# A change to a kernel

A Trainium2 kernel in raw Bass. Each change is traced through the code before it is run; then its result is given, and at the end why.

## The inputs

From the reference program:

~~~python
D_MODEL = 1024
BATCH = 1
SEQ = 512
DEPTH = 2
HEAD_DIM = 64
EPS = 1e-6
NEG_INF = -1e30
A_HEADS = 8
A_BRANCHES = ((128, 1), (512, 4), (2048, 16))
T5_BUCKETS = 32
T5_MAX_DIST = 1024
B_HEADS = 8
B_Q_RANK = 768
B_KV_RANK = 256
B_NOPE = 64
B_ROPE = 32
B_V = 64
ROPE_BASE = 10000.0
ATTN_BLOCK = 128
C_GROUPS = 8
C_GROUP_W = 64
C_CHUNK = 128
C_WIDTH = C_GROUPS * C_GROUP_W
D_HEADS = 8
GRID_W = 64
NA_ROWS = 8
NA_COLS = 16
FFN_HIDDEN = -(-8 * D_MODEL // (3 * 256)) * 256
A_WIDTH = A_HEADS * HEAD_DIM
D_WIDTH = D_HEADS * HEAD_DIM
EVEN_IN = 3 * A_WIDTH + B_Q_RANK + B_KV_RANK + B_ROPE
EVEN_MIX = A_WIDTH + B_HEADS * B_V
ODD_IN = 2 * C_WIDTH + 3 * D_WIDTH
ODD_MIX = C_WIDTH + D_WIDTH
N_EVEN = (DEPTH + 1) // 2
N_ODD = DEPTH // 2
DEPTH_2 = 1
HEAD_SIZE = 64
D_RWKV = D_MODEL
N_HEADS_RWKV = D_RWKV // HEAD_SIZE
DECAY_RANK = 64
AAA_RANK = 64
GATE_RANK = 128
VRES_RANK = 32
D_CONV = D_MODEL
CONV_WIDTH = 31
D_FF = 4 * D_MODEL
RMS_EPS = 1e-6
LN_EPS = 1e-5
DEPTH_3 = 1
def setup_inputs(seed=0):
    out = dict(first_inputs(seed))
    for name, value in second_inputs(seed + 1).items():
        if name != "x":
            out[name + "_2"] = value
    for name, value in third_inputs(seed + 2).items():
        if name != "x":
            out[name + "_3"] = value
    return out
def setup_inputs(seed=0):
    import zlib
    import numpy as np
    out = dict(_drawn_inputs(seed))
    spreads = {}
    factors = {'w_decay_up_2': 5.265,
     'k_k_2': 2.712,
     'gn_gain_2': 4.637,
     'gn_bias_2': 8.0,
     'conv_b_2': 8.0,
     'conv_ln_gain_2': 4.426,
     'conv_ln_bias_2': 8.0,
     'rel_bias_3': 6.65,
     'norm_mix_g_3': 3.576,
     'm_conv_w_3': 3.237,
     'm_conv_b_3': 200.0,
     'm_norm_g_3': 27.861,
     'da_lambda_3': 8.0,
     'da_norm_g_3': 25.915,
     'norm_ffn_g_3': 4.461,
     'ffn_conv_b_3': 4.79,
     'norm_ple_g_3': 200.0,
     'w_ple_gate_3': 28.744,
     'norm_final_g_3': 24.369,
     'p_3': 8.0,
     'w_ple_3': 8.0}
    for name, (base, spread) in spreads.items():
        noise = np.random.default_rng([zlib.crc32(name.encode()), seed]).standard_normal(out[name].shape)
        drawn = base * np.exp(spread * noise) if base else spread * noise
        out[name] = __import__('jax').numpy.asarray(drawn.astype(out[name].dtype))
    for name, factor in factors.items():
        out[name] = (out[name] * factor).astype(out[name].dtype)
    return out
~~~

## The kernel

This version passes the check below. Parts that the changes do not touch are left out, as marked.

~~~python
import math
from contextlib import ExitStack
import numpy as np
import concourse.bass as bass
from concourse import mybir
F32 = mybir.dt.float32
F32R = mybir.dt.float32r
ACT = mybir.ActivationFunctionType
ALU = mybir.AluOpType
AX = mybir.AxisListType.X
P = 128
S = 512
ST = S // P
D = 1024
DT = D // P
HD = 64
SLAB = 4096
# ... lines 18 to 23 left out
NEG = -1e30
LCH = 64
# ... lines 26 to 29 left out
    def __init__(self, nc, ctx, name, step=1, credit=8):
        self.sem = ctx.enter_context(nc.semaphore(name))
        self.step, self.credit = step, credit
        self.base = credit * step
    def done(self, n):
        return (n + 1) * self.step + self.base
    def freed(self, n, depth):
        return (n + 1 - depth) * self.step + self.base
    def advance(self, n):
        self.base += n * self.step
# ... lines 40 to 50 left out
def constants():
# ... lines 52 to 57 left out
    out["c_logtimes"] = np.tile(np.where(times > 0, np.log(np.maximum(times, 1)), NEG).astype(f), (8, 1))
    out["c_causal_d"] = np.tile(np.where(d <= 0, 0, NEG).astype(f), (8, 1))
# ... lines 60 to 71 left out
    sq = [i == j, np.ones((P, P), bool), i + j == P - 1, same,
# ... lines 73 to 85 left out
SQ = dict(ident=0, ones=1, flip=2, headones=3)
NTOP = 4
MASK = dict(upper=0, upper_incl=1, lev0=2, lev1=3, lev2=4, lev3=5, lev4=6, lev5=7, lev0t=8, eye=9)
NMASK = 10
# ... lines 90 to 94 left out
VOFF, NVEC = {}, 0
for _n, _k in VECS:
    VOFF[_n] = NVEC
    NVEC += _k
def build(nc, a, out, scratch, stop=None):
# ... lines 100 to 106 stand in the diff
            return ctx.enter_context(nc.sbuf_tensor(name, shape, F32, allow_name_mangling=True))
        def sb_both(ctx, name, shape):
            with nc.sbuf_tensor(name + "_cut", shape, F32R, allow_name_mangling=True) as seen:
                pass
            return sb(ctx, name, shape), seen
        weights_here = [sem("weights_here0", 16), sem("weights_here1", 16)]
        tile_done = sem("tile_done")
        rounded = sem("rounded")
        cut = sem("cut")
        cut_acts = sem("cut_acts")
        act_took = sem("act_took")
        dve_took = sem("dve_took")
# ... lines 119 to 124 stand in the diff
        flipped = sem("flipped")
        rows_stored = sem("rows_stored", 16)
        grid_stored = sem("grid_stored", 16)
        stored = sem("stored", 16)
        squared = sem("squared")
        tail_sq = sem("tail_sq")
        tail_hi = sem("tail_hi")
        tail_sum = sem("tail_sum")
        scaled = sem("scaled")
        early_hi = sem("early_hi")
        summed = sem("summed")
        rooted = sem("rooted")
# ... lines 137 to 149 stand in the diff
        ada_prod = sem("ada_prod")
        ada_sum = sem("ada_sum")
        ada_red = sem("ada_red")
# ... lines 153 to 157 left out
        mq = {n: sem("mq_" + n, 16 if n == "table" else 1) for n in ("table", "sq", "sum", "lo", "stat", "root", "ready", "kpe")}
        gated = sem("gated")
        mp = {n: sem("mp_" + n, 16 if n in ("stored", "rows", "last_rows", "band") else 1) for n in
              ("hi", "lo", "made", "took", "pre", "log", "e4", "stored", "conv", "rows", "last_rows", "band", "bcol_t")}
        en = {n: sem("en_" + n) for n in ("turned", "p_t", "ple", "rounded", "cut", "stat", "root", "scaled", "sg", "sig", "xdone", "sq", "sum", "y", "col", "rcol",
                                          "out_act", "out_dve")}
        mx = {n: sem("mx_" + n, 16 if n in ("spilled", "back") else 1) for n in ("both", "stat", "root", "shaped", "hi", "lo", "rounded", "cut", "act", "dve", "glu", "prod", "own", "zsum", "mean",
                                          "centered", "sq", "sqsum", "var", "scaled", "silu", "xr", "lo_in", "partsum", "spilled", "lo_act", "back")}
        rk = {n: sem("rk_" + n) for n in ("kk", "k2", "rks", "keysq", "keysum", "ss", "rn", "made", "spread", "bonsum", "bon", "ba", "ba_took",
                                          "ab", "ab_sb", "yinit", "ka", "mk_took", "tr", "tr_sb", "c", "p", "p_sb", "yy", "y", "w", "w_sb",
                                          "u", "u_sb", "h", "h_sb", "y_out", "yc", "ysq", "var", "rstd", "yn", "turn", "out", "fin")}
        mg = dict(words=mq["table"], root=mq["root"], wt=en["turned"], wt_took=mp["took"], sub=mx["centered"], vn=en["scaled"], mixed=mixed,
                  gated=gated, turned=turned)
        with nc.Block() as block:
# ... lines 172 to 178 stand in the diff
        ring, ring_cut = sb_both(top, "ring", [P, 2, SLAB])
        ring_hi_f, ring_hi = sb_both(top, "ring_hi", [P, 2, SLAB])
        pool_words = ring_hi_f[:].rearrange("p s c -> p (s c)")
        work = sb(top, "work", [P, 4, S])
        sqsum, r_row = work[:, 2, :], work[:, 3, :]
        r_col = sb(top, "r_col", [P, ST])
        squares = sb(top, "squares", [P, NTOP, P])
        vecs = sb(top, "vecs", [P, NVEC])
        eps = sb(top, "eps", [P, 4])
        mod, c_act = sb(top, "mod", [P, 48]), sb(top, "c_act", [P, DT])
        gains = sb(top, "gains", [P, 4, DT])
        gain_m, gain_f, gain_fm, gain_23 = (gains[:, n, :] for n in range(4))
        ident, ones, headones = (squares[:, SQ[n], :] for n in ("ident", "ones", "headones"))
        bank = [top.enter_context(nc.psum_tensor(f"bank{i}", [P, S], F32)) for i in range(8)]
# ... lines 193 to 195 left out
        def projection(n, load, dmas=1):
            plan.append(dict(n=n, load=load, dmas=dmas, at=len(plan), s0=0, split=True, fresh=False, words=SLAB))
            return plan[-1]
        def follow(*fresh, plainly=(), from_zero=()):
            at = 0
            for g in plan:
                at = 0 if any(g is z for z in from_zero) else at
# ... lines 203 to 218 left out
        def issue(sp, g, j, idx):
            last = g["load"](sp, ring[:, idx[1], :], j, idx[1]) if g.get("by_slot") else g["load"](sp, ring[:, idx[1], :], j)
            for d in last:
                d.then_inc(weights_here[idx[1]].sem, 16)
        def run_ahead(sp, g, used, between=None):
# ... lines 224 to 231 left out
        def tail_on_act(act, n, gain, both=None):
            act.wait_ge(dve_took.sem, dve_took.done(n))
            if n >= 3:
                act.wait_ge(tail_sum.sem, tail_sum.done(n - 3))
            if both:
                act.activation(work[:, n % 2, :] if n else both["one"], x[:, n, :], ACT.Square)
                act.activation(both["tmp"][n % 2] if n else sqsum, x[:, n, :], ACT.Square, scale=both["gain"](n)).then_inc(tail_sq.sem, 1)
            else:
                act.activation(work[:, n % 2, :] if n else sqsum, x[:, n, :], ACT.Square).then_inc(tail_sq.sem, 1)
            if gain:
                act.activation(h_hi[:, n, :], x[:, n, :], ACT.Copy, scale=gain(n)).then_inc(tail_hi.sem, 1)
# ... lines 243 to 245 left out
        def tail_on_pool(pool, both=None):
            pool.wait_ge(tail_sq.sem, tail_sq.done(0))
            for n in range(1, DT):
                pool.wait_ge(tail_sq.sem, tail_sq.done(n))
                if both:
                    pool.tensor_tensor(both["one"], both["one"], work[:, n % 2, :], ALU.add)
                pool.tensor_tensor(sqsum, sqsum, both["tmp"][n % 2] if both else work[:, n % 2, :], ALU.add)
                pool.drain().then_inc(tail_sum.sem, 1)
# ... lines 254 to 269 left out
        def project(g, lo, hi=None, src=None, cut_here=(), scalar=None, vector=None, kts=None, group=1, tiles=None, mode="ch", cols=None,
# ... lines 271 to 276 left out
            n, s0 = g["n"], g["s0"]
# ... lines 278 to 311 left out
                dve.wait_ge(weights_here[slot].sem, weights_here[slot].done(g["dmas"] * (j // 2 + 1) - 1) + (0 if i is None else i * (16 * g["dmas"])))
# ... lines 313 to 406 left out
                dve.wait_ge(weights_here[slot].sem, weights_here[slot].done(g["dmas"] * used + nxt["dmas"] - 1))
# ... lines 408 to 574 left out
        def norm(src, n, gain, dst, eps_col=0, shift=None, tail=None):
# ... lines 576 to 619 left out
        def tok_to_ch(src, tiles, take, extra_act=None):
# ... lines 621 to 638 left out
        def load_stage(*pairs):
            with nc.Block() as block:
                @block.sync
                def _(sp):
                    for dst, src in pairs:
                        sp.dma_start(dst, src).then_inc(loaded.sem, 16)
                    sp.wait_ge(loaded.sem, loaded.done(len(pairs) - 1))
            loaded.advance(len(pairs))
# ... lines 647 to 672 left out
        def attention(pairs, rows, q_of, k_of, scale, v_of, vdim, store, band=None, ops=None, causal=False, wide=None, at=h, beneath=None, each_pair=None, act_extra=None, dve_extra=None):
# ... lines 674 to 836 left out
        g_ev_in = listed([ev_words(1536), ev_words(2048), ev_words(0), ev_words(512), ev_words(2560, 32), ev_words(1024), ukv_words(0), uq_words(0), ukv_words(1), uq_words(4)])
# ... lines 838 to 863 left out
        g_out2 = split_k(a["w_out_2"], [8, 8])
# ... lines 865 to 878 left out
        follow(g_ev_out, g_od_out, g_out2, g_gates3, plainly=(g_lora, g_end),
               from_zero=(g_out2,))
        htiles, hcut, hhi = ([b[:, k, :] for k in range(DT)] for b in (h, h_cut, h_hi))
        tab_a, tab_d, _, grid_rows, rows_m = scratch
        def spill(k):
            return bass.AP(tensor=tab_a.tensor, offset=k * P * (2 * S - 1) + 2 * S, ap=[[S, P], [1, S]])
        def toeplitz_rows(band, table, hd):
            return band[:, hd, :], bass.AP(tensor=table.tensor, offset=hd * P * (2 * S - 1), ap=[[1, P], [1, BAND]])
        lay0 = ExitStack()
        q_a, q_a_cut = sb_both(lay0, "q_a", [P, 4, S])
        k_a_, v_a, v_b = (sb(lay0, n_, [P, 4, S]) for n_ in ("k_a0", "v_a", "v_b"))
        c_qkv, c_qkv_cut = sb_both(lay0, "c_qkv", [P, 8, S])
        c_hi_f, c_hi = sb_both(lay0, "c_hi", [P, 8, S])
        o_tok = c_hi_f[:, 0:4, :]
        q_b, k_b = h[0:96, :, :], h_hi_f[0:96, :, :]
        band_raw = ring[:].rearrange("p s c -> p (s c)")[:, 0:8 * BAND].rearrange("p (h j) -> p h j", h=8)
# ... lines 895 to 914 stand in the diff
                    sp.dma_start(rpb[:, 48:79], a["od_rpb"].rearrange("h r c -> (h r) c")).then_inc(grid_stored.sem, 16)
                    sp.wait_ge(dve_half.sem, dve_half.done(3))
                    sp.dma_start(tab_a[:, 0, :], toep[:, 0, 0:2 * S - 1]).then_inc(rows_stored.sem, 16)
# ... lines 918 to 937 stand in the diff
                    dve.wait_ge(padded.sem, padded.done(5))
                    for n, heads in enumerate((8, 8, 4, 4)):
                        dve.wait_ge(turned.sem, turned.done(n))
                        cols = slice(n % 2 * S, n % 2 * S + S)
                        dve.tensor_tensor(toep[0:heads, n // 2, cols], bank[4 + n][0:heads, :], mask8[0:heads, n // 2, cols],
# ... lines 943 to 970 stand in the diff
            dve_half.advance(4)
        def cut_beneath(g, tiles):
            slot = g["s0"]
            halves = [slice(0, SLAB // 2), slice(SLAB // 2, SLAB)]
            def on_act(act, i, u):
                if i == 2 and 2 <= u < 6:
                    src, lo, hi = tiles[u - 2]
                    act.activation(hi, src, ACT.Copy).then_inc(early_hi.sem, 1)
                if i == 3 and u in (0, 2):
                    if u == 0:
                        act.wait_ge(maxed.sem, maxed.done(3 * 8 - 1))
                        act.wait_ge(weights_here[slot].sem, weights_here[slot].done(0))
                    act.activation(ring_hi[:, slot, halves[u // 2]], ring[:, slot, halves[u // 2]], ACT.Copy).then_inc(early_hi.sem, 1)
            def on_dve(dve, i, u):
                if i == 2 and 3 <= u < 7:
                    src, lo, hi = tiles[u - 3]
                    dve.wait_ge(early_hi.sem, early_hi.done(u - 3))
                    dve.tensor_tensor(lo, src, hi.bitcast(F32), ALU.subtract)
                if i == 3 and u in (2, 4):
                    part = halves[u // 2 - 1]
                    dve.wait_ge(early_hi.sem, early_hi.done(3 + u // 2))
                    last = dve.tensor_tensor(ring_cut[:, slot, part], ring[:, slot, part], ring_hi[:, slot, part].bitcast(F32), ALU.subtract)
                    if u == 4:
                        last.then_inc(cut.sem, 1)
# ... lines 995 to 1002 left out
        def upright(band, heads, here, ops, add=None, raw=None):
            flat, n = band.rearrange("p h j -> p (h j)"), heads * 2
# ... lines 1005 to 1046 left out
        def ending(gain):
            BANKS, HALVES = 6, 2
            s0 = g_end["s0"]
            slot_of = lambda sl: (s0 + sl) % 2
            here = {0: 2, 1: 1, 2: 3}
            def until(eng, name, n):
                eng.wait_ge(en[name].sem, en[name].done(n))
# ... lines 1054 to 1086 left out
                            last.then_inc(en["turned"].sem, 1)
# ... lines 1088 to 1146 left out
                            act.activation(sq_last if n == DT - 1 else work[:, n % 2, :] if n else sqsum, x[:, n, :], ACT.Square).then_inc(en["sq"].sem, 1)
# ... lines 1148 to 1167 left out
                                dve.tensor_tensor(half(ring_cut, sl, c), half(ring, sl, c), half(ring_hi, sl, c).bitcast(F32), ALU.subtract).then_inc(en["cut"].sem, 1)
# ... lines 1169 to 1387 left out
        def copy_x(src, k):
            with nc.Block() as block:
                @block.vector
                def _(dve):
                    dve.tensor_copy(x[:, k, :], src)
        def rwkv(rkv, a_t, ld, gate):
            TURNS, LEV, G = S // LCH, 5, range(2)
            per = dict(kk=1, k2=1, rks=1, keysq=1, keysum=1, ss=1, rn=1, made=1, spread=1, bonsum=1, bon=1, ba=2, ba_took=2, ab=1,
                       ab_sb=1, yinit=1, ka=2, mk_took=2, tr=3, tr_sb=3, c=LEV, p=2 * LEV, p_sb=2 * LEV, yy=2 * LEV, y=2 * LEV, w=2, w_sb=2, u=2, u_sb=2,
                       h=2, h_sb=2, y_out=1, yc=1, ysq=1, var=1, rstd=1, yn=1, turn=1, out=1, fin=1)
            def until(eng, name, t, n=None):
# ... lines 1399 to 1426 stand in the diff
                def r_of(t):
                    return rkv[:, 0:DT, tok(t)]
# ... lines 1429 to 1457 left out
                with nc.Block() as block:
                    @block.tensor
                    def _(pe):
# ... lines 1461 to 1487 left out
                        def turned(to, src):
# ... lines 1489 to 1500 left out
                        for T in range(TURNS + 1):
                            t, new = T - 1, T < TURNS
# ... lines 1503 to 1565 left out
                                    last.then_inc(rk["yy"].sem, 1)
# ... lines 1567 to 1571 left out
                    def _(dve):
# ... lines 1573 to 1591 left out
                        def bonus(t):
                            until(dve, "bonsum", t)
                            until(dve, "fin", t - 3)
                            dve.tensor_tensor(bon[t % 3], by8(N), v_of(t), ALU.mult).then_inc(rk["bon"].sem, 1)
                        def center(t):
# ... lines 1597 to 1601 left out
                            dve.tensor_tensor(yc, by8(Y), wide(mean[:]), ALU.subtract).then_inc(rk["yc"].sem, 1)
# ... lines 1603 to 1619 left out
                        for T in range(TURNS + 1):
                            t, new, more = T - 1, T < TURNS, T + 1 < TURNS
                            ym = y_m[T % 2]
                            if new:
# ... lines 1624 to 1629 stand in the diff
                                dve.tensor_tensor(y_t, ab_sb, mask("lev0t"), ALU.mult)
                            if t >= 0:
                                for g in G:
                                    until(dve, "u", t, g)
                                    dve.tensor_copy(four(u_sb, g), by4(VV[g])).then_inc(rk["u_sb"].sem, 1)
                            if new:
                                dve.drain()
                                dve.tensor_tensor(ym, ym, eye8, ALU.add)
                                dve.tensor_tensor(y_t, y_t, eye8, ALU.add).then_inc(rk["yinit"].sem, 1)
# ... lines 1639 to 1651 left out
                            for l in range(LEV if new else 0):
# ... lines 1653 to 1674 left out
                                if l == 4:
                                    if more:
                                        spread_on(T + 1)
# ... lines 1678 to 1685 stand in the diff
                    def _(act):
                        def squares_of_keys(t):
                            until(act, "kk", t)
                            until(act, "spread", t - 1)
                            act.activation(sqk, kk, ACT.Square).then_inc(rk["keysq"].sem, 1)
# ... lines 1691 to 1693 left out
                        def growth(t):
                            act.activation(e_m, l_of(t), ACT.Exp, scale=DECAY).then_inc(rk["made"].sem, 1)
                        def key_roots(t):
# ... lines 1697 to 1699 left out
                            act.activation(nrm, nrm, ACT.Exp, scale=-0.5).then_inc(rk["rn"].sem, 1)
                        def square_of_y(t):
                            until(act, "yc", t)
                            until(act, "fin", t - 1)
                            act.activation(ysq, yc, ACT.Square).then_inc(rk["ysq"].sem, 1)
# ... lines 1705 to 1713 left out
                        for T in range(TURNS + 1):
                            t, new, more = T - 1, T < TURNS, T + 1 < TURNS
                            if t >= 0:
                                for g in G:
# ... lines 1718 to 1723 stand in the diff
                                until(act, "yinit", T - 1)
                                act.activation(ab_sb, by8(PP[0]), ACT.Copy).then_inc(rk["ab_sb"].sem, 1)
                                until(act, "y_out", T - 2)
                                for n, to in enumerate((b_t, k_t, v_s)):
                                    until(act, "tr", T, n)
                                    act.activation(to[T % 2], by8(PP[1 - n % 2]), ACT.Copy).then_inc(rk["tr_sb"].sem, 1)
                            for l in range(LEV if new else 0):
                                for g in G:
# ... lines 1732 to 1736 left out
                                    act.activation(four(p_sb, g), by4(PP[g]), ACT.Copy).then_inc(rk["p_sb"].sem, 1)
# ... lines 1738 to 1753 left out
                    def _(pool):
                        def scaled_keys(t):
                            until(pool, "spread", t - 1)
                            pool.tensor_tensor(kk, k_of(t), per_head("k_k"), ALU.mult).then_inc(rk["kk"].sem, 1)
                        def mixed_keys(t):
# ... lines 1759 to 1763 left out
                            pool.drain().then_inc(rk["k2"].sem, 1)
                        def bonus_terms(t):
# ... lines 1766 to 1768 left out
                            pool.tensor_tensor(rks, rks, per_head("r_k"), ALU.mult).then_inc(rk["rks"].sem, 1)
# ... lines 1770 to 1780 left out
                        mixed_keys(0)
                        bonus_terms(0)
                        for T in range(TURNS + 1):
# ... lines 1784 to 1789 stand in the diff
                                        until(pool, "p", (n - 3) // LEV, 2 * ((n - 3) % LEV) + 1)
                                    pool.tensor_tensor(c_m[n % 3], ab_sb, mask(f"lev{l + 1}"), ALU.mult).then_inc(rk["c"].sem, 1)
                                    if more and l == 1:
# ... lines 1793 to 1796 left out
                                        bonus_terms(T + 1)
                            if t >= 0:
# ... lines 1799 to 1815 stand in the diff
            project(g, [hidden_cut[:, k, :] for k in range(HT)], hi, src=[hidden[:, k, :] for k in range(HT)], cut_here=range(8, HT),
                    vector=add_to_x, kts=g["kts"], group=g["group"], **bodies)
        def down(g, hidden, hidden_cut, hidden_hi, tail):
            HT = FF1 // P
            with ExitStack() as ctx:
                more = ctx.enter_context(nc.sbuf_tensor("hidden_hi2", [P, 11, S], F32R, allow_name_mangling=True))
                hi = [hidden_hi[:, k, :] for k in range(8)] + [more[:, k, :] for k in range(11)] + [h_hi[:, 5 + k, :] for k in range(3)]
                project(g, [hidden_cut[:, k, :] for k in range(HT)], hi, src=[hidden[:, k, :] for k in range(HT)], cut_here=range(8, HT),
                        vector=add_to_x, kts=g["kts"], group=g["group"], tail=tail, late_from=5)
        def cut_early(hidden, hidden_cut, hidden_hi, ready):
            def on_act(act):
                ready(act)
                for k in range(8):
                    act.activation(hidden_hi[:, k, :], hidden[:, k, :], ACT.Copy).then_inc(early_hi.sem, 1)
            def on_dve(dve):
                for k in range(8):
                    dve.wait_ge(early_hi.sem, early_hi.done(k))
                    dve.tensor_tensor(hidden_cut[:, k, :], hidden[:, k, :], hidden_hi[:, k, :].bitcast(F32), ALU.subtract)
            return on_act, on_dve
        def modulation(ctx):
            ada_w, ada_acc = sb(ctx, "ada_w", [P, DT, 512]), sb(ctx, "ada_acc", [P, 3, 512])
            GU = 11
# ... lines 1838 to 1841 left out
            def multiply(act, c):
                act.wait_ge(ada_here.sem, ada_here.done(c))
                for k in range(DT):
                    act.activation(ada_w[:, k, :], ada_w[:, k, :], ACT.Copy, scale=c_act[:, k:k + 1]).then_inc(ada_prod.sem, 1)
# ... lines 1846 to 1867 left out
        def mixing_front(z, gl, rkv, lo, keep, r_final, ld, a_t):
            TAPS, BANKS, HALVES = 31, 6, 2
            NS, s0 = len(mix_slabs), g_mix["s0"]
# ... lines 1871 to 1878 left out
            tiles = []
# ... lines 1880 to 1898 left out
            def until(eng, name, n):
                eng.wait_ge(mx[name].sem, mx[name].done(n))
# ... lines 1901 to 1988 left out
                        act.activation(tmp[k % 2] if k else total, z[:, k, :], ACT.Square).then_inc(mx["sq"].sem, 1)
# ... lines 1990 to 2044 left out
                                          ALU.subtract).then_inc(mx["cut"].sem, 1)
# ... lines 2046 to 2070 left out
                    dve.scalar_tensor_tensor(sum_both, sum_x, EPS, sum_fx, ALU.mult, ALU.add).then_inc(mx["both"].sem, 1)
# ... lines 2072 to 2162 left out
                        pool.drain().then_inc(mx["sqsum"].sem, 1)
# ... lines 2164 to 2171 left out
        def gated_ffn(g_gu, g_down, tail, with_modulation=False):
            with ExitStack() as ctx:
# ... lines 2174 to 2197 left out
                GU = 11
# ... lines 2199 to 2223 left out
                project(g_gu, hcut, hhi, rms=True, vector=gate_and_mul, act_body=gu_act, pool_body=gu_pool, early=early,
                        sp_body=gu_sp, pe_body=gu_pe, pe_wait=gu_pe_wait, dve_body=gu_dve, sp_last=lambda sp: fetch(sp, GU - 2))
# ... lines 2226 to 2264 left out
                down_background(g_down, hidden, hidden_cut, hidden_hi,
                                dict(sp_body=down_sp, act_body=down_act, pool_body=down_pool, pe_body=down_pe, pe_wait=down_pe_wait, dve_body=down_dve,
# ... lines 2267 to 2273 left out
        with lay0:
            with ExitStack() as ctx:
# ... lines 2276 to 2278 left out
                def until(eng, name, n):
                    eng.wait_ge(mq[name].sem, mq[name].done(n))
# ... lines 2281 to 2293 left out
                def take_ev(dve, j, m, ps, n, s):
                    if j < 2:
# ... lines 2296 to 2301 stand in the diff
                        dve.tensor_tensor(k_b[0:64, 2 * m, :], ps[0:64, :], rkv[0:64, :], ALU.mult)
                        return dve.tensor_tensor(k_b[0:64, 2 * m + 1, :], ps[64:128, :], rkv[64:128, :], ALU.mult)
# ... lines 2304 to 2306 left out
                    dve.drain()
                    return dve.tensor_tensor(q_b[64:96, head, :], q_b[64:96, head, :], ssq[64:96, m % 2, :], ALU.add)
# ... lines 2309 to 2314 stand in the diff
                    if j in (1, 2):
                        for k in range(4 * j - 4, 4 * j):
                            act.wait_ge(dve_took.sem, dve_took.done(k))
                            if k in (3, 4, 5, 7):
                                until(act, "sum", summands.index(k - 2))
                            act.activation(c_hi[:, k, :], c_qkv[:, k, :], ACT.Copy, scale=c_gain(k))
                            act.activation(ssq[:, k // 6, :] if k in (0, 6) else work[:, k % 2, :], c_qkv[:, k, :], ACT.Square).then_inc(mq["sq"].sem, 1)
# ... lines 2322 to 2335 left out
                def c_on_dve(dve, j):
                    if j in (2, 3):
                        for k in range(4 * j - 8, 4 * j - 4):
                            until(dve, "sq", k)
                            dve.scalar_tensor_tensor(c_qkv_cut[:, k, :], c_qkv[:, k, :], c_gain(k), c_hi[:, k, :].bitcast(F32), ALU.mult, ALU.subtract).then_inc(mq["lo"].sem, 1)
# ... lines 2341 to 2363 left out
                    if j == 6:
                        until(pe, "lo", 7)
# ... lines 2366 to 2379 stand in the diff
                return dve.tensor_scalar(o_tok[:, u // 2, (i * 2 + u % 2) * HD:(i * 2 + u % 2 + 1) * HD], ps[:, 0:HD], r, None, ALU.mult)
            def bands_in(sp):
# ... lines 2382 to 2385 left out
            q_b_hi, k_b_hi = (ring_hi[:].rearrange("p s c -> p (s c)")[:, c:c + 8 * S].rearrange("p (k s) -> p k s", k=8) for c in (0, 8 * S))
            attention(4, 96, lambda i: q_b[:, 2 * i:2 * i + 2, :], lambda i: k_b[:, 2 * i:2 * i + 2, :], 96 ** -0.5,
                      lambda i, u, t: v_b[:, t, (i * 2 + u % 2) * HD:(i * 2 + u % 2 + 1) * HD], HD, to_o_tok, wide=(q_b_hi, k_b_hi, h_cut, h_hi), at=c_qkv,
# ... lines 2389 to 2402 left out
            project(g_ev_out, [b[:, k, :] for b, n in ((q_a_cut, 0), (c_hi, 4)) for k in range(n, n + 4)], [c_qkv_cut[:, k, :] for k in range(8)],
                    src=[b[:, k, :] for b, n in ((q_a, 0), (c_hi_f, 4)) for k in range(n, n + 4)],
                    cut_here=range(4), k_order=[4, 5, 6, 7, 0, 1, 2, 3], vector=add_to_x, tail=lambda k: vec("norm_ffn0", k))
        gated_ffn(g_gu0, g_down0, lambda k: vec("norm_mix1", k))
        with ExitStack() as lay1:
# ... lines 2408 to 2415 left out
            with ExitStack() as ctx:
# ... lines 2417 to 2421 left out
                def until(eng, name, n):
                    eng.wait_ge(mg[name].sem, mg[name].done(n))
# ... lines 2424 to 2482 left out
                        last.then_inc(mg["mixed"].sem, 1)
# ... lines 2484 to 2488 left out
                        last.then_inc(mg["turned"].sem, 1)
# ... lines 2490 to 2503 left out
                project(g_od_in, hcut, hhi, rms=True, scalar=keep_od, scalar_tiles=lambda j: () if j in (2, 3) else (0, 1, 2, 3),
                        vector=lambda dve, j, m, ps, n, s: dve.tensor_tensor((q_d, k_d)[j - 2][:, m, :], ps[:], r_row, ALU.mult),
                        vector_tiles=lambda j: (0, 1, 2, 3) if j in (2, 3) else (), mode=lambda j: "ch" if j in (2, 3) else "tok", cols=lambda j: 512,
                        sp_body=words_here, sp_last=lambda sp: bands_of(sp, early_heads), sp_end=late_bands, pe_body=turn_weights, pe_wait=weights_taken,
# ... lines 2508 to 2529 left out
        with ExitStack() as blk2:
            with ExitStack() as lay2:
# ... lines 2532 to 2536 left out
                lo = work[:, 0:2, :]
                with ExitStack() as ctx:
# ... lines 2539 to 2547 stand in the diff
            with ExitStack() as ctx:
                hidden, hidden_cut = sb_both(ctx, "hidden2", [P, FF2 // P, S])
                extra_f, extra = sb_both(ctx, "hidden_hi", [P, 8, S])
                def relu_sq(act, j, m, ps, n, s):
                    act.activation(work[:, m, :], ps[:], ACT.Relu)
                    act.drain()
                    return act.activation(hidden[:, n, :], work[:, m, :], ACT.Square)
                project(g_ff_in, hcut, hhi, src=htiles, cut_here=range(DT), scalar=relu_sq, looped=True,
# ... lines 2556 to 2587 left out
                    def until(eng, name, n):
                        eng.wait_ge(mp[name].sem, mp[name].done(n))
# ... lines 2590 to 2678 left out
                                sp.dma_start(bass.AP(tensor=rows_m.tensor, offset=start[u], ap=[[ROW, MH], [1, wide[u]]]), e4[:, u, 0:wide[u]]).then_inc(mp["stored"].sem, 16)
# ... lines 2680 to 2875 left out
~~~

## The check

Each version is built for the chip and then run in the instruction-level simulator with its race detector on. The run must end, and the outputs must be finite and agree with the reference within bounds. A version can fail by a data race, a semaphore race, a deadlock, NaN or inf, wrong values, a read of memory that it has not written, or a refusal by the build. The simulator fills memory that was never written with NaN and refuses most reads of bytes that still belong to an earlier tile.

## Change 1, to the kernel above

~~~diff
--- before.py
+++ after.py
@@ -100,7 +100,7 @@
     top = ExitStack()
     with top:
         counts = []
-        def sem(name, step=1, credit=8):
+        def sem(name, step=1, credit=0):
             counts.append(Count(nc, top, name, step, credit))
             return counts[-1]
         def sb(ctx, name, shape):
@@ -119,6 +119,7 @@
         act_half = sem("act_half")
         dve_half = sem("dve_half")
         loaded = sem("loaded", 16)
+        vecs_here = sem("vecs_here", 16)
         bands_here = sem("bands_here", 16)
         padded = sem("padded", 16)
         bands_a = sem("bands_a", 16)
@@ -137,13 +138,13 @@
         turned = sem("turned")
         staged = sem("staged")
         scored = sem("scored")
-        maxed = sem("maxed")
-        exped = sem("exped")
-        weighed = sem("weighed")
-        pturned = sem("pturned")
-        pcopied = sem("pcopied")
-        mixed = sem("mixed")
-        outdone = sem("outdone")
+        maxed = sem("maxed", credit=8)
+        exped = sem("exped", credit=8)
+        weighed = sem("weighed", credit=8)
+        pturned = sem("pturned", credit=8)
+        pcopied = sem("pcopied", credit=8)
+        mixed = sem("mixed", credit=8)
+        outdone = sem("outdone", credit=8)
         consts_made = sem("consts_made")
         pool_did = sem("pool_did")
         ada_here = sem("ada_here", 16)
@@ -172,7 +173,8 @@
             @block.sync
             def _(sp):
                 for c in counts:
-                    sp.sem_inc(c.sem, c.base)
+                    if c.base:
+                        sp.sem_inc(c.sem, c.base)
         x = sb(top, "x", [P, DT, S])
         h, h_cut = sb_both(top, "h", [P, DT, S])
         h_hi_f, h_hi = sb_both(top, "h_hi", [P, DT, S])
@@ -895,20 +897,20 @@
         band_a = pool_words[:, 0:8 * BAND].rearrange("p (h j) -> p h j", h=8)
         with ExitStack() as ctx:
             xtok = h[:].rearrange("p k s -> p (k s)").rearrange("p (t d) -> p t d", t=ST)
-            onehot = pool_words[0:32, 0:2048].rearrange("p (n c) -> p n c", n=2)
-            mask8, toep = (pool_words[0:8, c:c + 2048].rearrange("p (n c) -> p n c", n=2) for c in (2048, 4096))
-            rpb, table = pool_words[0:120, 6144:6144 + 127], pool_words[0:32, 6272:6288]
+            flat_of = lambda t: t[:].rearrange("p k s -> p (k s)")
+            onehot = flat_of(k_a_)[0:32, :].rearrange("p (n c) -> p n c", n=2)
+            mask8, toep = (flat_of(t)[0:8, :].rearrange("p (n c) -> p n c", n=2) for t in (v_a, v_b))
+            rpb, table = q_a[0:120, 0, 0:127], q_a[0:32, 1, 0:16]
             gain0 = lambda k: vec("norm_mix0", k)
+            sq = [c_hi_f[:, k, :] for k in range(DT)]
+            halves = [slice(0, SLAB // 2), slice(SLAB // 2, SLAB)]
             with nc.Block() as block:
                 @block.sync
                 def _(sp):
-                    for dst, src in ((table[:, 0:8], a["t5_bias"]), (table[:, 8:12], a["rel_bias_3"]),
-                                     (onehot[:, 0, :], a["c_onehot_a"]), (onehot[:, 1, :], a["c_onehot_d"]),
-                                     (mask8[:, 0, :], a["c_logtimes"]), (mask8[:, 1, :], a["c_causal_d"])):
-                        sp.dma_start(dst, src).then_inc(padded.sem, 16)
-                    for dst, src in ((squares[:], a["c_squares"][:, 0:NTOP * P].rearrange("p (n q) -> p n q", n=NTOP)),
-                                     (xtok, a["x"].rearrange("(t p) d -> p t d", p=P)), (vecs[:], a["vecs"])):
+                    for dst, src in ((xtok, a["x"].rearrange("(t p) d -> p t d", p=P)),
+                                     (squares[:], a["c_squares"][:, 0:NTOP * P].rearrange("p (n q) -> p n q", n=NTOP))):
                         sp.dma_start(dst, src).then_inc(loaded.sem, 16)
+                    sp.dma_start(vecs[:], a["vecs"]).then_inc(vecs_here.sem, 16)
                     for j in range(2):
                         issue(sp, g_ev_in, j, (0, j))
                     sp.wait_ge(consts_made.sem, consts_made.done(0))
@@ -918,20 +920,18 @@
                     sp.dma_start(tab_d[:, 0, :], toep[0:4, 1, 0:2 * S - 1]).then_inc(stored.sem, 16)
                     sp.wait_ge(grid_stored.sem, grid_stored.done(0))
                     sp.dma_start(grid_rows.rearrange("h (r c) -> (h r) c", c=127), rpb).then_inc(stored.sem, 16)
-                    sp.wait_ge(rows_stored.sem, rows_stored.done(0))
-                    sp.wait_ge(stored.sem, stored.done(1))
                 @block.tensor
                 def _(pe):
                     pe.wait_ge(padded.sem, padded.done(5))
                     for n, (c0, heads) in enumerate(((0, 8), (0, 8), (8, 4), (8, 4))):
                         nc.tensor.matmul(bank[4 + n][0:heads, :], table[:, c0:c0 + heads], onehot[:, n // 2, n % 2 * S:n % 2 * S + S],
                                          start=True, stop=True).then_inc(turned.sem, 1)
-                    pe.wait_ge(loaded.sem, loaded.done(2))
+                    pe.wait_ge(loaded.sem, loaded.done(1))
                     for k in range(DT):
                         if k >= 4:
-                            pe.wait_ge(dve_took.sem, dve_took.done(k - 4))
+                            pe.wait_ge(dve_half.sem, dve_half.done(k - 4))
                         for t in range(ST):
-                            last = nc.tensor.transpose(bank[k % 4][:, t * P:(t + 1) * P], xtok[:, t, k * P:(k + 1) * P], ident)
+                            last = nc.tensor.transpose(bank[k][:, t * P:(t + 1) * P], xtok[:, t, k * P:(k + 1) * P], ident)
                         last.then_inc(turned.sem, 1)
                 @block.vector
                 def _(dve):
@@ -943,28 +943,47 @@
                                           ALU.add).then_inc(dve_half.sem, 1)
                     for k in range(DT):
                         dve.wait_ge(turned.sem, turned.done(4 + k))
-                        dve.tensor_copy(x[:, k, :], bank[k % 4][:]).then_inc(dve_took.sem, 1)
-                    dve.wait_ge(turned.sem, turned.done(DT + 3))
+                        dve.tensor_copy(x[:, k, :], bank[k][:]).then_inc(dve_took.sem, 1)
+                    dve.wait_ge(vecs_here.sem, vecs_here.done(0))
+                    dve.drain()
                     for k in range(DT):
                         tail_on_dve(dve, k, gain0)
+                    for n, part in enumerate(halves):
+                        dve.wait_ge(early_hi.sem, early_hi.done(n))
+                        last = dve.tensor_tensor(ring_cut[:, 0, part], ring[:, 0, part], ring_hi[:, 0, part].bitcast(F32), ALU.subtract)
+                    last.then_inc(cut.sem, 1)
                 @block.scalar
                 def _(act):
+                    for dst, src in ((table[:, 0:8], a["t5_bias"]), (table[:, 8:12], a["rel_bias_3"]),
+                                     (onehot[:, 0, :], a["c_onehot_a"]), (onehot[:, 1, :], a["c_onehot_d"]),
+                                     (mask8[:, 0, :], a["c_logtimes"]), (mask8[:, 1, :], a["c_causal_d"])):
+                        act.dma_start(dst, src).then_inc(padded.sem, 16)
+                    act.wait_ge(vecs_here.sem, vecs_here.done(0))
                     for k in range(DT):
-                        if k == 0:
-                            act.wait_ge(turned.sem, turned.done(DT + 3))
-                        tail_on_act(act, k, gain0)
+                        act.wait_ge(dve_took.sem, dve_took.done(k))
+                        act.activation(h_hi[:, k, :], x[:, k, :], ACT.Copy, scale=gain0(k)).then_inc(tail_hi.sem, 1)
+                    act.wait_ge(weights_here[0].sem, weights_here[0].done(g_ev_in["dmas"] - 1))
+                    for part in halves:
+                        act.activation(ring_hi[:, 0, part], ring[:, 0, part], ACT.Copy).then_inc(early_hi.sem, 1)
+                    for k in range(DT):
+                        act.activation(sq[k], x[:, k, :], ACT.Square).then_inc(tail_sq.sem, 1)
                 @block.gpsimd
                 def _(pool):
                     for c, v in enumerate((EPS, LN_EPS, GN_EPS, EPS * EPS)):
                         pool.memset(eps[:, c:c + 1], v)
                     pool.memset(rpb, 0.0).then_inc(consts_made.sem, 1)
-                    tail_on_pool(pool)
+                    for k in range(1, DT):
+                        pool.wait_ge(tail_sq.sem, tail_sq.done(k))
+                        pool.tensor_tensor(sqsum, sqsum if k > 1 else sq[0], sq[k], ALU.add)
+                        pool.drain().then_inc(tail_sum.sem, 1)
+            assert g_ev_in["s0"] == 0
+            g_ev_in["precut"] = True
             tail_over(gain0)
-            loaded.advance(3)
+            early_hi.advance(2)
+            loaded.advance(2)
+            vecs_here.advance(1)
             padded.advance(6)
             grid_stored.advance(1)
-            rows_stored.advance(1)
-            stored.advance(2)
             consts_made.advance(1)
             turned.advance(DT + 4)
             dve_took.advance(DT)
@@ -1399,28 +1418,30 @@
                 if t >= 0:
                     eng.wait_ge(rk[name].sem, rk[name].done(t * per[name] + (per[name] - 1 if n is None else n)))
             with ExitStack() as ctx:
-                flat, at = [pool_words, ring[:].rearrange("p s c -> p (s c)"), work[:].rearrange("p k s -> p (k s)")], [0, 0, 0]
+                slot = g_out2["s0"]
+                flat, at = [pool_words, x[:].rearrange("p k s -> p (k s)"), ring[:, 1 - slot, :], work[:].rearrange("p k s -> p (k s)")], [0, 0, 0, 0]
+                assert slot == 0
                 def tiles(n=1):
                     got = []
                     for _ in range(n):
-                        r = next(i for i in range(3) if at[i] + S <= flat[i].shape[1])
+                        r = next(i for i in range(4) if at[i] + S <= flat[i].shape[1])
                         got.append(flat[r][:, at[r]:at[r] + S].rearrange("p (c q) -> p c q", c=DT))
                         at[r] += S
                     return got if n > 1 else got[0]
-                masks = flat[2][:, 0:NMASK * LCH].rearrange("p (n q) -> p n q", n=NMASK)
-                at[2] = NMASK * LCH
+                masks = flat[3][:, 0:NMASK * LCH].rearrange("p (n q) -> p n q", n=NMASK)
+                at[3] = NMASK * LCH
+                c_m, (y_t, p_sb, ab_sb), (k2, rks) = tiles(3), tiles(3), tiles(2)
                 m_ak, m_rb, m_rk, v_s, b_t, k_t, y_m, hs = (tiles(2) for _ in range(8))
-                y_t, p_sb, ab_sb, u_sb = tiles(4)
-                c_m, bon = tiles(3), tiles(3)
-                kk, e_m, k2, nrm, rks = tiles(5)
+                u_sb, bon = tiles(), tiles(3)
+                kk, e_m, nrm = tiles(3)
                 yc, fin = tiles(2)
                 sqk, ysq, w_sb = nrm, fin, u_sb
                 e_all = sb(ctx, "e_all", [P, DT, 1 + LCH])
                 e_p, e_c = e_all[:, :, 0:LCH], e_all[:, :, 1:1 + LCH]
                 eend, rest = sb(ctx, "eend", [P, 2, DT]), sb(ctx, "k_rest", [P, DT])
                 mean, var = sb(ctx, "gn_mean", [P, DT]), sb(ctx, "gn_var", [P, DT])
-                load_stage((masks, a["c_masks"].rearrange("p (n q) -> p n q", n=NMASK)))
                 heads = [slice(0, 64), slice(64, 128)]
+                halves = [slice(0, SLAB // 2), slice(SLAB // 2, SLAB)]
                 PP, UU, VV, Y, N = bank[0:2], bank[2:4], bank[4:6], bank[6], bank[7]
                 def tok(t):
                     return slice(t * LCH, (t + 1) * LCH)
@@ -1624,6 +1645,8 @@
                                 for g in G:
                                     x4 = UU[g][:].rearrange("p (c two q) -> p c two q", c=4, two=2)
                                     until(dve, "ba", T, g)
+                                    if T == 0 and g == 0:
+                                        dve.wait_ge(loaded.sem, loaded.done(0))
                                     dve.tensor_tensor(four(ym, g), x4[:, :, 1, :], mask("lev0", 4), ALU.mult)
                                     dve.tensor_tensor(four(m_rb[T % 2], g), x4[:, :, 0, :], mask("upper_incl", 4), ALU.mult).then_inc(rk["ba_took"].sem, 1)
                                 until(dve, "ab_sb", T)
@@ -1678,8 +1701,14 @@
                                     if t >= 0:
                                         emit(t)
                             if not new:
+                                def split_half(n):
+                                    dve.wait_ge(early_hi.sem, early_hi.done(n))
+                                    part = halves[n]
+                                    return dve.tensor_tensor(ring_cut[:, slot, part], ring[:, slot, part], ring_hi[:, slot, part].bitcast(F32), ALU.subtract)
+                                split_half(0)
                                 center(t)
                                 variance(t)
+                                split_half(1).then_inc(cut.sem, 1)
                                 normed(t)
                                 emit(t)
                     @block.scalar
@@ -1718,6 +1747,11 @@
                                     until(act, "w", t, g)
                                     until(act, "y_out", t - 1)
                                     act.activation(four(w_sb, g), by4(VV[g]), ACT.Copy).then_inc(rk["w_sb"].sem, 1)
+                            if not new:
+                                until(act, "yy", T - 1)
+                                act.wait_ge(weights_here[slot].sem, weights_here[slot].done(0))
+                                for part in halves:
+                                    act.activation(ring_hi[:, slot, part], ring[:, slot, part], ACT.Copy).then_inc(early_hi.sem, 1)
                             if new:
                                 until(act, "ab", T)
                                 until(act, "c", T - 1)
@@ -1784,6 +1818,8 @@
                             t, new, more = T - 1, T < TURNS, T + 1 < TURNS
                             if new:
                                 until(pool, "ab_sb", T)
+                                if T == 0:
+                                    pool.wait_ge(loaded.sem, loaded.done(0))
                                 for l in range(LEV):
                                     n = T * LEV + l
                                     if n >= 3:
@@ -1799,17 +1835,17 @@
                                 finish(t)
                     @block.sync
                     def _(sp):
-                        for k in range(DT):
-                            sp.dma_start(x[:, k, :], spill(k)).then_inc(mx["back"].sem, 16)
-                        sp.wait_ge(mx["back"].sem, mx["back"].done(DT - 1))
-                mx["back"].advance(DT)
+                        sp.dma_start(masks, a["c_masks"].rearrange("p (n q) -> p n q", n=NMASK)).then_inc(loaded.sem, 16)
+                        issue(sp, g_out2, 0, (0, slot))
+                loaded.advance(1)
+                early_hi.advance(2)
+                g_out2["precut"] = True
                 for name, n in per.items():
                     rk[name].advance(n * TURNS)
             with nc.Block() as block:
                 @block.sync
                 def _(sp):
-                    for j in range(2):
-                        issue(sp, g_out2, j, (0, (g_out2["s0"] + j) % 2))
+                    issue(sp, g_out2, 1, (0, 1 - slot))
         def down_background(g, hidden, hidden_cut, hidden_hi, bodies):
             HT = FF1 // P
             hi = [hidden_hi[:, k, :] for k in range(8)] + [h_cut[:, k, :] for k in range(8)] + [h_hi[:, k, :] for k in range(6)]
@@ -2296,6 +2332,8 @@
                         return dve.tensor_tensor(c_qkv[:, j * 4 + m, :], ps[:], r_row, ALU.mult)
                     if j == 4:
                         return dve.tensor_tensor(kr[64:128, 0, :], ps[0:64, :], r_row[0:64, :], ALU.mult)
+                    if j == 2 and m == 0:
+                        rows_gone(dve)
                     if j in (2, 3):
                         return dve.tensor_tensor((q_a, k_a_)[j - 2][:, m, :], ps[:], r_row, ALU.mult)
                     if j == 6:
@@ -2309,6 +2347,7 @@
                 def keep_v(act, j, m, ps, n, s):
                     if j == 8 and m == 0:
                         until(act, "ready", 0)
+                        rows_gone(act)
                     to, col = (v_a, r_col) if j == 5 else (v_b, rkv_col)
                     return act.activation(to[:, m, :], ps[:], ACT.Copy, scale=col[:, m:m + 1])
                 def c_on_act(act, j):
@@ -2366,14 +2405,20 @@
                 def roots_read(pe, j, m):
                     if j == 6 and m == 1:
                         until(pe, "root", 0)
+                def rows_gone(eng):
+                    eng.wait_ge(rows_stored.sem, rows_stored.done(0))
+                    eng.wait_ge(stored.sem, stored.done(1))
                 def table_here(sp, j):
                     if j == 1:
+                        rows_gone(sp)
                         sp.dma_start(cs[:], a["c_turn"]).then_inc(mq["table"].sem, 16)
                 project(g_ev_in, hcut + [c_qkv_cut[:, k, :] for k in range(DT)], hhi + [c_hi[:, k, :] for k in range(DT)], rms=True, kts=g_ev_in["kts"],
                         vector=take_ev, vector_tiles=lambda j: () if j in (5, 8) else (0, 1, 2, 3), scalar=keep_v,
                         scalar_tiles=lambda j: (0, 1, 2, 3) if j in (5, 8) else (), tiles=lambda j: [64] if j == 4 else [P] * 4,
                         mode=lambda j: "tok" if j in (5, 8) else "ch", cols=lambda j: 64 if j == 4 else 512, sp_body=table_here, pe_body=c_on_pe,
                         pe_wait=roots_read, act_body=c_on_act, dve_body=c_on_dve, pool_body=c_on_pool, slab_pre=swapped_columns)
+                rows_stored.advance(1)
+                stored.advance(2)
                 for name, n in dict(table=1, sq=DT, sum=6, lo=DT, stat=1, root=1, ready=1, kpe=1).items():
                     mq[name].advance(n)
             def to_o_tok(dve, i, u, ps, r):
@@ -2539,9 +2584,18 @@
                     keep, r_final = sb(ctx, "keep", [P, 26]), sb(ctx, "r_final", [P, S])
                     mixing_front(z, gate_a, rkv, lo, keep, r_final[:], ld, a_t)
                 rwkv(rkv, a_t, ld, gate_a)
+                def x_back(sp, j):
+                    if j == 1:
+                        for k in range(DT):
+                            sp.dma_start(x[:, k, :], spill(k)).then_inc(mx["back"].sem, 16)
+                def add_modulated(dve, j, m, ps, n, s):
+                    if n == 0:
+                        dve.wait_ge(mx["back"].sem, mx["back"].done(DT - 1))
+                    return dve.scalar_tensor_tensor(x[:, n, :], ps[:], mod[:, 16 + n:17 + n], x[:, n, :], ALU.mult, ALU.add)
                 project(g_out2, [rkv_cut[:, k, :] for k in range(DT)] + [z_cut[:, k, :] for k in range(DT)], [rkv_cut[:, DT + k, :] for k in range(2 * DT)],
                         src=[rkv[:, k, :] for k in range(DT)] + [z[:, k, :] for k in range(DT)], cut_here=range(2 * DT), kts=g_out2["kts"], group=2,
-                        vector=lambda dve, j, m, ps, n, s: dve.scalar_tensor_tensor(x[:, n, :], ps[:], mod[:, 16 + n:17 + n], x[:, n, :], ALU.mult, ALU.add))
+                        vector=add_modulated, sp_body=x_back)
+                mx["back"].advance(DT)
             norm(x, DT, lambda k: gain_f[:, k:k + 1], h, shift=lambda k: mod[:, 24 + k:25 + k])
             s_one = sb(late, "s_one", [P, S])
             gain3 = lambda k: gain_23[:, k:k + 1]
~~~

### Trace

1. Hunks in order.
   - `sem` default credit goes from 8 to 0. The `maxed` to `outdone` group keeps 8, and the initial `sem_inc` is skipped at zero.
   - `vecs_here` is added.
   - The opening stage moves its tables from `pool_words` into `q_a`, `k_a_`, `v_a` and `v_b`. It uses eight banks, orders the ACT work anew, puts squares in `c_hi_f` and cuts slab 0 early (`early_hi`, `cut`, `precut`).
   - `rwkv` tiles use `pool_words`, `x`, `ring[:, 1 - slot, :]` and `work`. Masks load inside the block, and slab 0 of `g_out2` is loaded and cut there.
   - `project(g_ev_in)` gains `rows_gone`. `project(g_out2)` gains `x_back` and `add_modulated`.

2. Credits: can a threshold fall to an unreachable or illegal value? `done(0)` is `step + base`, reachable at base 0. `freed(n, depth)` with n+1 < depth is negative at base 0. No printed line calls `freed`. The printed early waits are guarded (`if t >= 0`, `if n >= 3`, `if k >= 4`), and the attention group, the natural user of `freed`, keeps 8. `mg["mixed"]` is the Count that keeps its credit. Calls inside the left-out part of `project` cannot be seen. Both sides of each wait use one `base`, so nothing shown disagrees.

3. Opening loads. ACT issues six DMAs on `padded`; PE and DVE wait `done(5)` = 96, the full total. `loaded` carries two, and PE waits `done(1)` = 32, also full. `vecs_here` has one, and both ACT and DVE wait for it before using `gain0`. The Trainium skill's DMA page says only the full count means all data landed; every one of these waits is for the full count.

4. Table shapes. `flat_of(k_a_)[0:32, :]` is 2048 words, so n=2 by c=1024, sliced at 0 and 512. `rpb` occupies words 0..126 of row 0 of `q_a`; `table` occupies words 512..527. Pool's memset of `rpb` touches no table word. SP waits `consts_made` before the DMA into `rpb[:, 48:79]`.

5. Banks. Matmuls n=0..3 write banks 4..7, and DVE reads each and increments `dve_half`. Transposes k=0..3 write banks 0..3, fresh here. k=4 waits `dve_half.done(0)` and writes bank 4; k=7 waits `done(3)` and writes bank 7. DVE reads bank k after `turned.done(4+k)`; the last is `done(11)`, equal to the removed `done(DT + 3)`. Thus all eight transposes have read `xtok` before a tail step can reuse `h`. No bank collision.

6. DVE writes x[0..7], then `dve.drain()` precedes its tail steps. ACT waits `dve_took.done(k)` for each k before `h_hi`, and increments `tail_hi`. The body of `tail_on_dve` is left out; the eight `tail_hi` increments are the same count as before.

7. Squares. ACT writes sq[0..7] with eight `tail_sq` increments. Pool at k=1 waits `done(1)`, two increments, so sq[0] and sq[1] are complete, and `sqsum` is first written from sq[0]. k=4 reads `sqsum` after the preceding drain; k=7 ends with the seventh `tail_sum`. The old pool loop also gave seven. Both pool operands are SBUF, legal for GpSimd.

8. Early cut of `g_ev_in`. ACT waits all of `weights_here[0]` for slab 0, writes two halves of `ring_hi` and increments `early_hi` to 1 and 2. DVE waits each before replacing `ring[:, 0, part]` in place. `ring_hi` shares bytes with `pool_words`, yet no table is left there. One `cut` increment follows, the same protocol as `cut_beneath`. No cycle appears: of DVE's signals, ACT's earlier work needs only `dve_took`, which DVE supplies before its tail.

9. SP no longer waits for the row stores. Can the source bytes be overwritten? The stores read `v_b` (`toep`) and `q_a` (`rpb`). The first `q_a` write is j=2, m=0, directly after `rows_gone(dve)`. The `v_b` write at j=8 follows `rows_gone(act)`. `k_a_` and `v_a` have only compute readers, finished in the earlier block. SP calls `rows_gone` at j=1, so later band loads it issues see stored tables. `rows_gone` is defined before `project` runs, and bases advance only after `project`.

10. Rwkv tile count. Regions hold 16 + 8 + 8 + 2 = 34 tiles; work has 2048 − 640 = 1408 words, so two. Requests: 3+3+2+16+1+3+3+2 = 33. Fits. Placement: `pool_words` 0..7 is `c_m`, `y_t`, `p_sb`, `ab_sb`, `k2`, `rks`; 8..15 the `m_*` pairs and `v_s`; `x` takes `b_t`, `k_t`, `y_m`, `hs`; ring slot 1 takes `u_sb`, `bon`, `kk`, `e_m`, `nrm`, `yc`; `work` takes `fin`. Ring slot 0 holds no tile, so the weight DMA there overlaps none.

11. Masks. At T=0 DVE waits `loaded.done(0)` before `mask("lev0", 4)`, and Pool waits before `lev1`. Later printed mask uses on those engines follow in order.

12. Final turn: ACT writes `ring_hi[:, 0, :]`, tiles 0..7, at T=8 after `until(act, "yy", 7)`. Are those tiles dead? PE reads of `c_m` and `p_sb` precede the last `yy`. `ab_sb` is read by Pool for `c`, which precedes `p`. `k2` and `rks` for turn 7 are produced in iteration 6, and their reuse pattern puts their readers before the late levels. `y_t` is the sharp one: a DVE update of it after the last `yy` would be unordered with ACT. `y_t` is single, and in iteration T DVE overwrites it before `until(dve, "u", t, g)`, so `u` uses the doubled `y_m` and a last update of `y_t` serves nobody. Whether level 4 still writes it is in left-out lines; nothing printed shows it.

13. `weights_here[slot].done(0)` waits one DMA; the default `dmas` is 1, and `split_k` is left out. DVE's halves wait `early_hi.done(0)` and `done(1)`. ACT supplies these after `w` and `yy`, before any wait on `yc`, so `split_half(0)` ahead of `center` closes no cycle. The last half increments `cut`.

14. x return. Rwkv uses `x` as scratch; the reload moves to SP in the next `project` at j=1, after the block. The spill was already complete when SP formerly reloaded inside rwkv without a wait on it. `add_modulated` waits `back.done(7)` = 8×16 past base at n=0, before any read of x. Reading x before the reload is thereby excluded, and the PSUM operand is the only one in `scalar_tensor_tensor`. Slab 1 is issued into ring slot 1 after the rwkv block, when `u_sb` through `yc` are dead.

15. Weighing. No printed line gives a certain fault. The riskiest new access is ACT's write of `ring_hi` slot 0 over rwkv tiles; `until(act, "yy", T - 1)` orders it after the PE readers. Residual risks are a late DVE write of `y_t`, a race, and an unseen negative `freed` threshold. The forecast is a pass.

Verdict before the run: it passes the check (chance of passing: 69 in 100).

### Result

The version passed the check. It also gave the right result on a Trainium2 chip.

## Why change 1 passed

A near version failed with a data race:

~~~text
PsumBankConflict: PSUM bank conflict (core 0): Activation READ(bank0) and the earlier DVE READ(bank0) both use PSUM bank 0, partitions 0-31, and nothing orders them: the earlier instruction is DVE instruction #5 and engine Activation is only synchronized with DVE instructions through #0.
Prior Instruction I-174 : DVE TensorCopy wait:S[turned]>=5 out=[dt.float32@x_71_set:[[4096, 128], [1, 512]]] in=[dt.float32@bank0_set:[[512, 128], [1, 512]]] 
[cut]
~~~

From that version to this one:

~~~diff
--- before.py
+++ after.py
@@ -944,5 +944,5 @@
                     for k in range(DT):
                         dve.wait_ge(turned.sem, turned.done(4 + k))
-                        dve.tensor_copy(x[:, k, :], bank[k][:])
+                        dve.tensor_copy(x[:, k, :], bank[k][:]).then_inc(dve_took.sem, 1)
                     dve.wait_ge(vecs_here.sem, vecs_here.done(0))
                     dve.drain()
@@ -961,11 +961,11 @@
                     act.wait_ge(vecs_here.sem, vecs_here.done(0))
                     for k in range(DT):
-                        act.wait_ge(turned.sem, turned.done(4 + k))
-                        act.activation(h_hi[:, k, :], bank[k][:], ACT.Copy, scale=gain0(k)).then_inc(tail_hi.sem, 1)
+                        act.wait_ge(dve_took.sem, dve_took.done(k))
+                        act.activation(h_hi[:, k, :], x[:, k, :], ACT.Copy, scale=gain0(k)).then_inc(tail_hi.sem, 1)
                     act.wait_ge(weights_here[0].sem, weights_here[0].done(g_ev_in["dmas"] - 1))
                     for part in halves:
                         act.activation(ring_hi[:, 0, part], ring[:, 0, part], ACT.Copy).then_inc(early_hi.sem, 1)
                     for k in range(DT):
-                        act.activation(sq[k], bank[k][:], ACT.Square).then_inc(tail_sq.sem, 1)
+                        act.activation(sq[k], x[:, k, :], ACT.Square).then_inc(tail_sq.sem, 1)
                 @block.gpsimd
                 def _(pool):
@@ -987,4 +987,5 @@
             consts_made.advance(1)
             turned.advance(DT + 4)
+            dve_took.advance(DT)
             dve_half.advance(4)
         def cut_beneath(g, tiles):
~~~

The opening stage could most easily break where two engines want the same transposed tile. PE transposes x tile k into `bank[k]`, and DVE reads it after `turned.done(4 + k)` with `dve.tensor_copy(x[:, k, :], bank[k][:]).then_inc(dve_took.sem, 1)`. ACT stays off the banks: it waits `dve_took.done(k)` and reads `x[:, k, :]` both for `h_hi` and for `sq[k]`. DVE is thus the banks' only reader, and the increment completes with the copy, so x is written before ACT reads it.

The near version had ACT read `bank[k][:]` on `turned.done(4 + k)`, the same condition DVE's copy waited for, and the copy had no increment. The message names that copy, `wait:S[turned]>=5`, reading bank0, against an ACT read of bank0. With base 0, `turned.done(4)` is 5, so the instruction is tile 0's copy. The rule comes from the message and from the Trainium skill's PSUM page: two engines on one bank and quadrant must be ordered, two reads included. The page measured ScalarE-read with VectorE-read raising `PSUM_COLLISION`; no chip run of the near version is shown.

In `rwkv`, the early `ring_hi` writes wait for `until(act, "yy", T - 1)`.

The trace in hindsight. Steps 5 and 6 decided it: the banks' waits, then ACT's `dve_took.done(k)` before reading x. Neither asked whether ACT and DVE could read one bank together, the danger the near version shows; step 15 ranked the `rwkv` write over old tiles above it. Recounted: 16 + 8 + 8 + 2 = 34 tiles for 33 requested, `done(5)` = 96, seven `tail_sum` increments.

Step 2 on `freed`, step 12 on late `y_t` writes and step 13 on `split_k` rested on left-out lines. Step 14 took the spill's completion from the old code's lack of a wait. The pass settles these for the simulator's run; the chip run gave the right result too.

To carry over. When a change lets a second engine start earlier on a matmul or transpose result, check whether it reads the PSUM bank that another engine also reads on the same wait; two reads of one bank and quadrant need an order, which reading the SBUF copy behind the copy's own increment supplies.
